# A change to a kernel

A Trainium2 kernel in Tile. Each change is traced through the code before it is run; then its result is given, and at the end why.

## The inputs

From the reference program:

~~~python
D_MODEL = 1024
BATCH = 1
SEQ = 1024
DEPTH = 1
D_INNER = 2 * D_MODEL
D_ATTN = D_INNER // 2
D_SSM = D_INNER - D_ATTN
SB_HEAD_DIM = 64
SB_HEADS = D_ATTN // SB_HEAD_DIM
SSM_HEAD_DIM = 64
SSM_HEADS = D_SSM // SSM_HEAD_DIM
SSM_GROUPS = 2
SSM_STATE = 128
CONV_WIDTH = 4
SSD_CHUNK = 128
Q_BLOCK = 128
NORM_EPS = 1e-6
D_XBC = D_SSM + 2 * SSM_GROUPS * SSM_STATE
D_PROJ = 4 * D_ATTN + D_XBC + SSM_HEADS + D_SSM
DT_MIN = 1e-3
DT_MAX = 1e-1
kernel_name = "hybrid_stickbreak_ssd_layer"
_drawn_inputs = setup_inputs
def setup_inputs(seed: int = 0) -> dict:
    key = jax.random.key(seed)
    ks = jax.random.split(key, 16)
    f = jnp.float32
    nrm = jax.random.normal
    x = nrm(ks[0], (BATCH, SEQ, D_MODEL), f)
    c = nrm(ks[1], (BATCH, D_MODEL), f)
    w_ada = nrm(ks[2], (DEPTH, D_MODEL, 3 * D_MODEL), f) * D_MODEL ** -0.5
    b_ada = 0.02 * nrm(ks[3], (DEPTH, 3 * D_MODEL), f)
    norm_in_gain = 1.0 + 0.1 * nrm(ks[4], (DEPTH, D_MODEL), f)
    w_in = nrm(ks[5], (DEPTH, D_MODEL, D_PROJ), f) * D_MODEL ** -0.5
    conv_w = nrm(ks[6], (DEPTH, CONV_WIDTH, D_XBC), f) * CONV_WIDTH ** -0.5
    conv_b = 0.02 * nrm(ks[7], (DEPTH, D_XBC), f)
    dt0 = jnp.exp(jax.random.uniform(ks[8], (DEPTH, SSM_HEADS), f, math.log(DT_MIN), math.log(DT_MAX)))
    dt_bias = dt0 + jnp.log(-jnp.expm1(-dt0))
    a_log = jnp.log(jax.random.uniform(ks[9], (DEPTH, SSM_HEADS), f, 1.0, 16.0))
    d_skip = 1.0 + 0.1 * nrm(ks[10], (DEPTH, SSM_HEADS), f)
    sb_norm_gain = 1.0 + 0.1 * nrm(ks[11], (DEPTH, D_ATTN), f)
    ssm_norm_gain = 1.0 + 0.1 * nrm(ks[12], (DEPTH, D_SSM), f)
    w_out = nrm(ks[13], (DEPTH, D_INNER, D_MODEL), f) * D_INNER ** -0.5
    norm_f_gain = 1.0 + 0.1 * nrm(ks[14], (D_MODEL,), f)
    return {"x": x, "c": c, "w_ada": w_ada, "b_ada": b_ada, "norm_in_gain": norm_in_gain,
            "w_in": w_in, "conv_w": conv_w, "conv_b": conv_b, "dt_bias": dt_bias,
            "a_log": a_log, "d_skip": d_skip, "sb_norm_gain": sb_norm_gain,
            "ssm_norm_gain": ssm_norm_gain, "w_out": w_out, "norm_f_gain": norm_f_gain}
def setup_inputs(seed=0):
    import zlib
    import numpy as np
    out = dict(_drawn_inputs(seed))
    spreads = {}
    factors = {'conv_b': 7.982, 'd_skip': 4.35}
    for name, (base, spread) in spreads.items():
        noise = np.random.default_rng([zlib.crc32(name.encode()), seed]).standard_normal(out[name].shape)
        drawn = base * np.exp(spread * noise) if base else spread * noise
        out[name] = jnp.asarray(drawn.astype(out[name].dtype))
    for name, factor in factors.items():
        out[name] = (out[name] * factor).astype(out[name].dtype)
    return out
~~~

## The kernel

This version passes the check below. Lines that stand in the diff are not repeated here, as marked.

~~~python
from contextlib import ExitStack
import concourse.bass as bass
import concourse.tile as tile
from concourse import mybir
from concourse.masks import make_identity
from concourse._compat import with_exitstack
F32 = mybir.dt.float32
F32R = mybir.dt.float32r
AF = mybir.ActivationFunctionType
ALU = mybir.AluOpType
AX = mybir.AxisListType
P = 128
S = 1024
D = 1024
KT = 8
TB = 8
HALF = 512
DP = 6672
EPS = 1e-6
C_Q, C_K, C_V, C_Z, C_XBC, C_DT, C_ZS = 0, 1024, 2048, 3072, 4096, 5632, 5648
@with_exitstack
def hybrid_layer_kernel(
    ctx: ExitStack,
    tc: tile.TileContext,
    x: bass.AP,
    c: bass.AP,
    w_ada: bass.AP,
    b_ada: bass.AP,
    norm_in_gain: bass.AP,
    w_in: bass.AP,
    conv_w: bass.AP,
    conv_b: bass.AP,
    dt_bias: bass.AP,
    a_log: bass.AP,
    d_skip: bass.AP,
    sb_norm_gain: bass.AP,
    ssm_norm_gain: bass.AP,
    w_out: bass.AP,
    norm_f_gain: bass.AP,
    out: bass.AP,
):
    nc = tc.nc
    V, A, G, T, SP = nc.vector, nc.scalar, nc.gpsimd, nc.tensor, nc.sync
    cp = ctx.enter_context(tc.tile_pool(name="cp", bufs=1))
    hp = ctx.enter_context(tc.tile_pool(name="hp", bufs=1))
    wp = ctx.enter_context(tc.tile_pool(name="wp", bufs=2))
    sp = ctx.enter_context(tc.tile_pool(name="sp", bufs=2))
    dr = ctx.enter_context(tc.tile_pool(name="dr", bufs=1, space=bass.MemoryType.DRAM))
    pj = ctx.enter_context(tc.tile_pool(name="pj", bufs=3, space=bass.MemoryType.PSUM))
    pz = ctx.enter_context(tc.tile_pool(name="pz", bufs=2, space=bass.MemoryType.PSUM))
    pt = ctx.enter_context(tc.tile_pool(name="pt", bufs=2, space=bass.MemoryType.PSUM))
    pv = ctx.enter_context(tc.tile_pool(name="pv", bufs=1, space=bass.MemoryType.PSUM))
    uid = [0]
    def mk(pool, tag, shape, dtype=F32, bufs=None):
        uid[0] += 1
        kw = {} if bufs is None else {"bufs": bufs}
        return pool.tile(shape, dtype, tag=tag, name=f"{tag}_{uid[0]}", **kw)
    def const(name, shape, dtype=F32):
        return cp.tile(shape, dtype, tag=name, name=name)
    def big(dtype=F32):
# ... lines 61 to 79 stand in the diff
    A.dma_start(rows[8:24, :], b_ada[:, 0:2048].rearrange("o (k p) -> (o k) p", p=P))
    A.dma_start(rows[24:32, :], norm_in_gain.rearrange("o (k p) -> (o k) p", p=P))
    A.dma_start(rows[32:80, :], conv_w.rearrange("o t (k p) -> (o t k) p", p=P))
    A.dma_start(rows[80:92, :], conv_b.rearrange("o (k p) -> (o k) p", p=P))
    A.dma_start(rows[92:100, :], sb_norm_gain.rearrange("o (k p) -> (o k) p", p=P))
    A.dma_start(rows[100:108, :], ssm_norm_gain.rearrange("o (k p) -> (o k) p", p=P))
    dsk = const("dsk", [8, 2])
    A.dma_start(dsk, d_skip.rearrange("o (k e) -> (o k) e", e=2))
    dsk_rows = const("dsk_rows", [8, P])
    V.tensor_copy(dsk_rows.rearrange("k (e r) -> k e r", e=2),
                  dsk.unsqueeze(2).broadcast_to([8, 2, 64]))
    dtb = const("dtb", [P, 16])
# ... lines 92 to 97 stand in the diff
    V.tensor_copy(cols, pr[:, :P])
    pr = bank(pv, "pv")
    T.transpose(pr[:, :8], dsk_rows, ident[0:8, 0:8])
    dcol = const("dcol", [P, 8])
    V.tensor_copy(dcol, pr[:, :8])
    cw = const("cw", [P, 60])
    V.tensor_scalar_mul(cw, cols[:, 32:92], 0.5)
    cact = const("cact", [P, 8])
    A.activation(cact, cols[:, 0:8], AF.Tanh, scale=0.5)
    V.scalar_tensor_tensor(cact, cact, 1.0, cols[:, 0:8], op0=ALU.add, op1=ALU.mult)
    V.tensor_scalar_mul(cact, cact, 0.5)
# ... lines 109 to 178 stand in the diff
        for kh in range(2):
            raw, whi, wlo = wtile(F32, "raw"), wtile(F32R, "whi"), wtile(F32R, "wlo")
            rv = raw[:, :4 * n].rearrange("p (k f) -> p k f", f=n)
            rs = slice(kh * HALF, (kh + 1) * HALF)
            SP.dma_start(rv[:, :, :256], w_in[0][rs, C_V + vc * 256:C_V + (vc + 1) * 256]
                         .rearrange("(k p) f -> p k f", p=P))
            if with_dt:
                SP.dma_start(rv[:, :, 256:272], w_in[0][rs, C_DT:C_DT + 16]
                             .rearrange("(k p) f -> p k f", p=P))
            split_w(raw[:, :4 * n], whi[:, :4 * n], wlo[:, :4 * n])
            wts.append((whi, wlo))
        for i in range(TB):
            ps = bank(pj, "pj")
            ts_ = slice(i * P, (i + 1) * P)
            for k in range(KT):
                whi, wlo = wts[k // 4]
                ws = slice((k % 4) * n, (k % 4 + 1) * n)
                T.matmul(ps[:, :n], h_hi[k][:, ts_], whi[:, ws], start=(k == 0), stop=False)
                T.matmul(ps[:, :n], h_hi[k][:, ts_], wlo[:, ws], start=False, stop=False)
                T.matmul(ps[:, :n], h_lo[k][:, ts_], whi[:, ws], start=False, stop=(k == KT - 1))
            for j in range(2):
# ... lines 200 to 210 stand in the diff
    V.scalar_tensor_tensor(ex, dt_f, -1.0, dt_f, op0=ALU.mult, op1=ALU.min)
    A.activation(ex, ex, AF.Exp)
    den = tmp3[:, 1, :]
    V.tensor_scalar_add(den, ex, 2.0)
    V.reciprocal(den, den)
    V.tensor_tensor(ex, ex, den, op=ALU.mult)
    usq = den
    V.tensor_tensor(usq, ex, ex, op=ALU.mult)
    ser = tmp3[:, 2, :]
    NT = 10
    V.tensor_scalar(ser, usq, 1.0 / (2 * NT + 1), 1.0 / (2 * NT - 1), op0=ALU.mult, op1=ALU.add)
    for n in range(NT - 2, -1, -1):
        V.tensor_tensor(ser, ser, usq, op=ALU.mult)
        V.tensor_scalar_add(ser, ser, 1.0 / (2 * n + 1))
    V.tensor_tensor(ser, ser, ex, op=ALU.mult)
    dt_t = const("dt_t", [P, TB, 16])
    dt_tf = dt_t.rearrange("p i h -> p (i h)")
    V.tensor_scalar(dt_tf, dt_f, 0.0, None, op0=ALU.max)
    V.scalar_tensor_tensor(dt_tf, ser, 2.0, dt_tf, op0=ALU.mult, op1=ALU.add)
    ld = const("ld", [P, TB, 16])
    ldf = ld.rearrange("p i h -> p (i h)")
    V.tensor_tensor(ld, dt_t, aneg.unsqueeze(1).broadcast_to([P, TB, 16]), op=ALU.mult)
    pr = bank(pt, "pt")
    T.matmul(pr[:, 0:P], tri, ldf, start=True, stop=True)
    T.matmul(pr[:, P:2 * P], trigt, ldf, start=True, stop=True)
    T.matmul(pr[:, 2 * P:3 * P], ldf, tri, start=True, stop=True)
    acum = const("acum", [P, TB, 16])
    V.tensor_copy(acum.rearrange("p i h -> p (i h)"), pr[:, 0:P])
    dte = const("dte", [P, TB, 16])
    A.activation(dte.rearrange("p i h -> p (i h)"), pr[:, P:2 * P], AF.Exp)
    acT = mk(sp, "cbm", [P, 2, P], bufs=2)[:, 0, :]
# ... lines 242 to 273 stand in the diff
            ts_ = slice(ch * P, (ch + 1) * P)
            abc = mk(sp, "be", [P, 8, P], bufs=3)
            r0 = ch * 16 + 8 * g
            A.dma_start(abc, acT_d[r0:r0 + 8, :].unsqueeze(0).broadcast_to([P, 8, P]))
            m = mk(sp, "at", [P, 8, P], bufs=2)
            for h in range(8):
                V.tensor_scalar(m[:, h, :], abc[:, h, :], acum[:, ch, 8 * g + h:8 * g + h + 1], 0.0,
                                op0=ALU.subtract, op1=ALU.min)
            A.activation(m, m, AF.Exp)
            A.activation(abc, abc, AF.Exp)
            cd = mk(sp, "cd", [P, 8], bufs=2)
            V.tensor_copy(cd, abc[:, :, P - 1])
            pc = bank(pt, "pt")
            T.matmul(pc[:, 0:P], Bt[:, ts_], Ct[:, ts_], start=True, stop=True)
            T.transpose(pc[:, P:2 * P], Bt[:, ts_], ident)
            cbm = mk(sp, "cbm", [P, 2, P], bufs=2)
            V.tensor_tensor(cbm[:, 0, :], pc[:, 0:P], tri, op=ALU.mult)
            V.tensor_copy(cbm[:, 1, :], pc[:, P:2 * P])
            V.tensor_tensor(m, m, cbm[:, 0:1, :].broadcast_to([P, 8, P]), op=ALU.mult)
            px = bank(pt, "pt")
            for j in range(4):
                T.transpose(px[:, j * P:(j + 1) * P], xs[4 * g + j][:, ts_], ident)
            xd = mk(sp, "yo", [P, 2, 8, 64], bufs=2)
            V.tensor_tensor(xd[:, 0], px.rearrange("p (h r) -> p h r", r=64),
                            dt_t[:, ch, hs].unsqueeze(2).broadcast_to([P, 8, 64]), op=ALU.mult)
            py = bank(pz, "pz")
            if ch > 0:
                G.tensor_tensor(abc, abc, Ct[:, ts_].unsqueeze(1).broadcast_to([P, 8, P]), op=ALU.mult)
            for j in range(4):
                for e in range(2):
                    h = 2 * j + e
                    po = py[64 * e:64 * e + 64, j * P:(j + 1) * P]
                    T.matmul(po, xd[:, 0, h, :], m[:, h, :], start=True, stop=(ch == 0))
                if ch > 0:
                    for e in range(2):
                        h = 2 * j + e
                        po = py[64 * e:64 * e + 64, j * P:(j + 1) * P]
                        T.matmul(po, st[:, h, :], abc[:, h, :], start=False, stop=True)
            for j in range(4):
                jj = 4 * g + j
                V.scalar_tensor_tensor(xs[jj][:, ts_], xs[jj][:, ts_], dcol[:, jj:jj + 1],
                                       py[:, j * P:(j + 1) * P], op0=ALU.mult, op1=ALU.add)
            if ch < TB - 1:
                G.tensor_tensor(xd[:, 1], xd[:, 0],
                                dte[:, ch, hs].unsqueeze(2).broadcast_to([P, 8, 64]), op=ALU.mult)
                pst = bank(pv, "pv")
                T.matmul(pst, cbm[:, 1, :], xd[:, 1].rearrange("p h r -> p (h r)"), start=True, stop=True)
                nst = mk(sp, "st", [P, 8, 64], bufs=2)
                psv = pst.rearrange("p (h r) -> p h r", r=64)
                if ch == 0:
                    V.tensor_copy(nst, psv)
                else:
# ... lines 326 to 333 stand in the diff
            A.activation(th[:, sl], ps[b], AF.Tanh, scale=0.5)
            V.scalar_tensor_tensor(th[:, sl], th[:, sl], 1.0, ps[b], op0=ALU.add, op1=ALU.mult)
        V.tensor_tensor(xs[j], xs[j], th, op=ALU.mult)
        SP.dma_start(u_d[j], xs[j])
        if j == 0:
            A.activation(sq_s, xs[j], AF.Square)
        else:
# ... lines 341 to 350 stand in the diff
            T.matmul(pr_[:, i:i + 1], sq[:, i * P:(i + 1) * P], ones[:, 0:1], start=True, stop=True)
        r = const(name, [P, TB])
# ... lines 353 to 369 stand in the diff
            sl = slice(b * HALF, (b + 1) * HALF)
            for e in range(2):
                lo, hi = 64 * e, 64 * e + 64
                ol, oh = 64 * (1 - e), 64 * (1 - e) + 64
# ... lines 374 to 380 stand in the diff
        for b in range(2):
            sl = slice(b * HALF, (b + 1) * HALF)
            for e in range(2):
# ... lines 384 to 440 stand in the diff
            else:
                sq = mk(sp, "th", [P, S], bufs=1)
                A.activation(sq[:, sl], pav, AF.Square)
# ... lines 444 to 490 stand in the diff
            for n, (y, w) in enumerate(((yh, w_h[k]), (yh, w_l[k]), (yl, w_h[k]))):
# ... lines 492 to 526 stand in the diff
        A.activation(sq, r, AF.Square, accum_out=fs[:, i:i + 1])
        A.activation(fs[:, i:i + 1], fs[:, i:i + 1], AF.Sqrt, scale=1.0 / D, bias=eps_t[:, 0:1])
        V.reciprocal(fs[:, i:i + 1], fs[:, i:i + 1])
        V.scalar_tensor_tensor(r, r, fs[:, i:i + 1], gf_b, op0=ALU.mult, op1=ALU.mult)
        SP.dma_start(out[0, i * P:(i + 1) * P, :], r)
_INS = ["x", "c", "w_ada", "b_ada", "norm_in_gain", "w_in", "conv_w", "conv_b", "dt_bias", "a_log",
        "d_skip", "sb_norm_gain", "ssm_norm_gain", "w_out", "norm_f_gain"]
_OUTS = [((1, S, D), "float32")]
def kernel(**inputs):
    import numpy as _np
    import concourse.bacc as _bacc
    import concourse.tile as _tile
    from concourse import mybir as _mybir
    from concourse.bass_utils import run_bass_kernel_spmd as _run
    nc = _bacc.Bacc("TRN2", target_bir_lowering=False, num_devices=1)
    arrays, args = {}, []
    for name in _INS:
        a = _np.ascontiguousarray(inputs[name])
        arrays[f"in_{name}_dram"] = a
        args.append(nc.dram_tensor(f"in_{name}_dram", a.shape, _mybir.dt.from_np(a.dtype), kind="ExternalInput").ap())
    for i, (shape, dtype) in enumerate(_OUTS):
        dt = _mybir.dt.from_np(_np.dtype(dtype))
        args.append(nc.dram_tensor(f"out_{i}_dram", shape, dt, kind="ExternalOutput").ap())
    with _tile.TileContext(nc) as tc:
        hybrid_layer_kernel(tc, *args)
    r = _run(nc, [arrays], core_ids=[0])
    got = tuple(r.results[0][f"out_{i}_dram"] for i in range(len(_OUTS)))
    return got[0]
~~~

## The check

Each version is built for the chip and then run in the instruction-level simulator with its race detector on. The run must end, and the outputs must be finite and agree with the reference within bounds. A version can fail by a data race, a semaphore race, a deadlock, NaN or inf, wrong values, a read of memory that it has not written, or a refusal by the build. The simulator fills memory that was never written with NaN and refuses most reads of bytes that still belong to an earlier tile. Tile gives a tile its slot at its first write; tiles of one tag take their slots in the order in which the code first writes them, while other ready work may be reordered; a deadlock over slots is found when the kernel is built.

## Change 1, to the kernel above

~~~diff
--- before.py
+++ after.py
@@ -61,19 +61,6 @@
         return mk(sp, "big", [P, S], dtype, bufs=8)
     def bank(pool, tag):
         return mk(pool, tag, [P, HALF])
-    ident = const("ident", [P, P])
-    make_identity(nc, ident)
-    ones = const("ones", [P, P])
-    G.memset(ones, 1.0)
-    tri = const("tri", [P, P])
-    G.affine_select(out=tri, in_=ones, compare_op=ALU.is_ge, fill=0.0, base=0,
-                    pattern=[[1, P]], channel_multiplier=-1)
-    trigt = const("trigt", [P, P])
-    G.affine_select(out=trigt, in_=ones, compare_op=ALU.is_gt, fill=0.0, base=0,
-                    pattern=[[-1, P]], channel_multiplier=1)
-    eps_t = const("eps_t", [P, 2])
-    G.memset(eps_t[:, 0:1], EPS)
-    G.memset(eps_t[:, 1:2], 4.0 * EPS)
     rows = mk(sp, "cbm", [P, 2, P], bufs=2)[:, 0, :]
     G.memset(rows, 0.0)
     A.dma_start(rows[0:8, :], c.rearrange("o (k p) -> (o k) p", p=P))
@@ -92,6 +79,19 @@
     A.dma_start(dtb, dt_bias.broadcast_to([P, 16]))
     alog = const("alog", [P, 16])
     A.dma_start(alog, a_log.broadcast_to([P, 16]))
+    ident = const("ident", [P, P])
+    make_identity(nc, ident)
+    ones = const("ones", [P, P])
+    G.memset(ones, 1.0)
+    tri = const("tri", [P, P])
+    G.affine_select(out=tri, in_=ones, compare_op=ALU.is_ge, fill=0.0, base=0,
+                    pattern=[[1, P]], channel_multiplier=-1)
+    trigt = const("trigt", [P, P])
+    G.affine_select(out=trigt, in_=ones, compare_op=ALU.is_gt, fill=0.0, base=0,
+                    pattern=[[-1, P]], channel_multiplier=1)
+    eps_t = const("eps_t", [P, 2])
+    G.memset(eps_t[:, 0:1], EPS)
+    G.memset(eps_t[:, 1:2], 4.0 * EPS)
     pr = bank(pv, "pv")
     T.transpose(pr[:, :P], rows, ident)
     cols = const("cols", [P, P])
@@ -109,70 +109,49 @@
     aneg = const("aneg", [P, 16])
     A.activation(aneg, alog, AF.Exp)
     V.tensor_scalar_mul(aneg, aneg, -1.0)
-    xt = []
-    ssq = const("ssq", [P, TB])
-    rstd = const("rstd", [P, TB])
-    for i in range(TB):
-        t = big()
-        SP.dma_start(t, x[0, i * P:(i + 1) * P, :])
-        xt.append(t)
-    for i in range(TB):
-        junk = mk(sp, "om", [P, 1028], bufs=2)
-        A.activation(junk[:, :S], xt[i], AF.Square, accum_out=ssq[:, i:i + 1])
-        A.activation(rstd[:, i:i + 1], ssq[:, i:i + 1], AF.Sqrt, scale=1.0 / D, bias=eps_t[:, 0:1])
-        V.reciprocal(rstd[:, i:i + 1], rstd[:, i:i + 1])
-        V.tensor_scalar_mul(xt[i], xt[i], rstd[:, i:i + 1])
-    shc = const("shc", [P, 8])
-    gsc = const("gsc", [P, 8])
-    h_hi, h_lo = [], []
-    for k in range(KT):
-        pa = bank(pv, "pv")
-        for s in range(2):
-            aw = mk(sp, "be", [P, KT, P], bufs=3)
-            SP.dma_start(aw, w_ada[0][:, s * D + k * P:s * D + (k + 1) * P]
-                         .rearrange("(k p) f -> p k f", p=P))
-            for kk in range(KT):
-                T.matmul(pa[:, s:s + 1], aw[:, kk, :], cact[:, kk:kk + 1],
-                         start=(kk == 0), stop=(kk == KT - 1))
-        V.tensor_tensor(shc[:, k:k + 1], pa[:, 0:1], cols[:, 8 + k:9 + k], op=ALU.add)
-        V.tensor_tensor(gsc[:, k:k + 1], pa[:, 1:2], cols[:, 16 + k:17 + k], op=ALU.add)
-        V.tensor_scalar(gsc[:, k:k + 1], gsc[:, k:k + 1], 1.0, cols[:, 24 + k:25 + k],
-                        op0=ALU.add, op1=ALU.mult)
-        hh = hp.tile([P, S], F32R, tag=f"hh{k}", name=f"hh{k}")
-        hl = hp.tile([P, S], F32R, tag=f"hl{k}", name=f"hl{k}")
-        hf = mk(sp, "at", [P, S], bufs=2)
-        for hb in range(2):
-            ptt = bank(pt, "pt")
-            for q in range(4):
-                i = hb * 4 + q
-                T.transpose(ptt[:, q * P:(q + 1) * P], xt[i][:, k * P:(k + 1) * P], ident)
-            sl = slice(hb * HALF, (hb + 1) * HALF)
-            A.activation(hf[:, sl], ptt, AF.Identity, scale=gsc[:, k:k + 1], bias=shc[:, k:k + 1])
-        V.tensor_copy(hh, hf)
-        (V if k % 2 else G).tensor_tensor(hl, hf, hh.bitcast(F32), op=ALU.subtract)
-        h_hi.append(hh)
-        h_lo.append(hl)
+    def run(gen):
+        for _ in gen:
+            pass
+    def chain(*gens):
+        for g_ in gens:
+            yield from g_
+    def weave(*parts):
+        live = [[g_, tot, 0.0] for g_, tot in parts]
+        while live:
+            it = min(live, key=lambda z: z[2] / z[1])
+            try:
+                it[2] += next(it[0])
+            except StopIteration:
+                live.remove(it)
+    h_hi, h_lo = [None] * KT, [None] * KT
     def split_w(raw, hi_ap, lo_ap):
         A.copy(hi_ap, raw)
         G.tensor_tensor(lo_ap, raw, hi_ap.bitcast(F32), op=ALU.subtract)
     def wtile(dtype, tag):
         return mk(wp, tag, [P, 1088], dtype)
-    def inproj_f(col):
-        raw, whi, wlo = wtile(F32, "raw"), wtile(F32R, "whi"), wtile(F32R, "wlo")
+    def load_f(col):
+        raw = wtile(F32, "raw")
+        SP.dma_start(raw[:, :KT * P].rearrange("p (k f) -> p k f", f=P),
+                     w_in[0][:, col:col + P].rearrange("(k p) f -> p k f", p=P))
+        return raw
+    def split_f(raw):
         n = KT * P
-        SP.dma_start(raw[:, :n].rearrange("p (k f) -> p k f", f=P),
-                     w_in[0][:, col:col + P].rearrange("(k p) f -> p k f", p=P))
+        whi, wlo = wtile(F32R, "whi"), wtile(F32R, "wlo")
         split_w(raw[:, :n], whi[:, :n], wlo[:, :n])
+        return whi, wlo
+    def mm_f(ps, whi, wlo, k):
+        ws = slice(k * P, (k + 1) * P)
+        for n, (w, h) in enumerate(((whi, h_hi[k]), (whi, h_lo[k]), (wlo, h_hi[k]))):
+            for b in range(2):
+                T.matmul(ps[b], w[:, ws], h[:, b * HALF:(b + 1) * HALF],
+                         start=(k == 0 and n == 0), stop=(k == KT - 1 and n == 2))
+    def inproj_f(col, res):
+        whi, wlo = split_f(load_f(col))
         ps = [bank(pj, "pj"), bank(pj, "pj")]
         for k in range(KT):
-            ws = slice(k * P, (k + 1) * P)
-            for w, hs in ((whi, (h_hi[k], h_lo[k])), (wlo, (h_hi[k],))):
-                for hi_i, h in enumerate(hs):
-                    for b in range(2):
-                        T.matmul(ps[b], w[:, ws], h[:, b * HALF:(b + 1) * HALF],
-                                 start=(k == 0 and w is whi and hi_i == 0),
-                                 stop=(k == KT - 1 and w is wlo))
-        return ps
+            mm_f(ps, whi, wlo, k)
+            yield 1.3
+        res.append(ps)
     def inproj_v(vc, with_dt, v_tiles, dt_raw):
         n = 272 if with_dt else 256
         wts = []
@@ -200,11 +179,109 @@
                 A.copy(v_tiles[j][:, i * P:(i + 1) * P], ps[:, j * P:(j + 1) * P])
             if with_dt:
                 V.tensor_tensor(dt_raw[:, i, :], ps[:, 256:272], dtb, op=ALU.add)
+            yield 2.6
     def v_alloc():
         return [mk(sp, "v", [P, S], bufs=3) for _ in range(2)]
+    xt = []
+    ssq = const("ssq", [P, TB])
+    rstd = const("rstd", [P, TB])
+    for i in range(TB):
+        t = big()
+        SP.dma_start(t, x[0, i * P:(i + 1) * P, :])
+        xt.append(t)
+    def aw_tile(k, s):
+        n = 2 * k + s
+        if n < 8:
+            tag = f"h{'hl'[s]}{7 - k}"
+            return hp.tile([P, KT, P], F32, tag=tag, name=f"aw{n}")
+        tag, bufs = (("bc", 4), ("be", 3), ("bc", 4), ("be", 3), ("bc", 4), ("be", 3), ("bc", 4), ("v", 3))[n - 8]
+        return mk(sp, tag, [P, KT, P], bufs=bufs)
+    aws = []
+    first = []
+    for k in range(KT):
+        pair = []
+        for s in range(2):
+            aw = aw_tile(k, s)
+            SP.dma_start(aw, w_ada[0][:, s * D + k * P:s * D + (k + 1) * P]
+                         .rearrange("(k p) f -> p k f", p=P))
+            pair.append(aw)
+        aws.append(pair)
+        if k < 2:
+            first.append(load_f(C_XBC + (10 if k == 0 else 8) * P))
+    for i in range(TB):
+        junk = mk(sp, "om", [P, 1028], bufs=2)
+        A.activation(junk[:, :S], xt[i], AF.Square, accum_out=ssq[:, i:i + 1])
+        A.activation(rstd[:, i:i + 1], ssq[:, i:i + 1], AF.Sqrt, scale=1.0 / D, bias=eps_t[:, 0:1])
+        V.reciprocal(rstd[:, i:i + 1], rstd[:, i:i + 1])
+        V.tensor_scalar_mul(xt[i], xt[i], rstd[:, i:i + 1])
+    shc = const("shc", [P, 8])
+    gsc = const("gsc", [P, 8])
+    first = [split_f(r_) for r_ in first]
+    ps_c = [bank(pj, "pj"), bank(pj, "pj")]
+    ps_b = [bank(pj, "pj"), bank(pz, "pz")]
+    for k in range(KT):
+        pa = bank(pv, "pv")
+        for s in range(2):
+            for kk in range(KT):
+                T.matmul(pa[:, s:s + 1], aws[k][s][:, kk, :], cact[:, kk:kk + 1],
+                         start=(kk == 0), stop=(kk == KT - 1))
+        V.tensor_tensor(shc[:, k:k + 1], pa[:, 0:1], cols[:, 8 + k:9 + k], op=ALU.add)
+        V.tensor_tensor(gsc[:, k:k + 1], pa[:, 1:2], cols[:, 16 + k:17 + k], op=ALU.add)
+        V.tensor_scalar(gsc[:, k:k + 1], gsc[:, k:k + 1], 1.0, cols[:, 24 + k:25 + k],
+                        op0=ALU.add, op1=ALU.mult)
+        hh = hp.tile([P, S], F32R, tag=f"hh{k}", name=f"hh{k}")
+        hl = hp.tile([P, S], F32R, tag=f"hl{k}", name=f"hl{k}")
+        hf = mk(sp, "at", [P, S], bufs=2)
+        for hb in range(2):
+            ptt = bank(pt, "pt")
+            for q in range(4):
+                i = hb * 4 + q
+                T.transpose(ptt[:, q * P:(q + 1) * P], xt[i][:, k * P:(k + 1) * P], ident)
+            sl = slice(hb * HALF, (hb + 1) * HALF)
+            A.activation(hf[:, sl], ptt, AF.Identity, scale=gsc[:, k:k + 1], bias=shc[:, k:k + 1])
+        V.tensor_copy(hh, hf)
+        V.tensor_tensor(hl, hf, hh.bitcast(F32), op=ALU.subtract)
+        h_hi[k], h_lo[k] = hh, hl
+        mm_f(ps_c, *first[0], k)
+        mm_f(ps_b, *first[1], k)
+    def conv_post(j, ps, dst):
+        u = mk(sp, "om", [P, 1028], bufs=2)
+        G.memset(u[:, 0:3], 0.0)
+        for b in range(2):
+            A.copy(u[:, 3 + b * HALF:3 + (b + 1) * HALF], ps[b])
+        V.tensor_scalar(dst, u[:, 3:3 + S], cw[:, 36 + j:37 + j], cw[:, 48 + j:49 + j],
+                        op0=ALU.mult, op1=ALU.add)
+        for tap in range(2, -1, -1):
+            V.scalar_tensor_tensor(dst, u[:, tap:tap + S], cw[:, 12 * tap + j:12 * tap + j + 1],
+                                   dst, op0=ALU.mult, op1=ALU.add)
+        th = mk(sp, "th", [P, S], bufs=1)
+        A.activation(th, dst, AF.Tanh)
+        V.scalar_tensor_tensor(dst, th, 1.0, dst, op0=ALU.add, op1=ALU.mult)
+    def conv_tile(j, dst):
+        res = []
+        yield from inproj_f(C_XBC + j * P, res)
+        conv_post(j, res[0], dst)
+    u_d = dr.tile([KT, P, S], F32, tag="u_d", name="u_d")
+    y_d = dr.tile([KT, P, S], F32, tag="y_d", name="y_d")
+    sq_s = mk(sp, "sq", [P, S], bufs=1)
+    xs = [None] * 8
+    Cg, Bg = [None, None], [None, None]
+    Cg[0] = mk(sp, "bc", [P, S], bufs=4)
+    Bg[0] = mk(sp, "bc", [P, S], bufs=4)
+    conv_post(10, ps_c, Cg[0])
+    conv_post(8, ps_b, Bg[0])
     v_cur = v_alloc()
     dt_raw = const("dt_raw", [P, TB, 16])
-    inproj_v(0, True, v_cur, dt_raw)
+    run(inproj_v(0, True, v_cur, dt_raw))
+    def xs_tiles(js):
+        for j in js:
+            xs[j] = big()
+            yield from conv_tile(j, xs[j])
+    def bc_tiles(g):
+        Cg[g] = mk(sp, "bc", [P, S], bufs=4)
+        yield from conv_tile(10 + g, Cg[g])
+        Bg[g] = mk(sp, "bc", [P, S], bufs=4)
+        yield from conv_tile(8 + g, Bg[g])
     dt_f = dt_raw.rearrange("p i h -> p (i h)")
     tmp3 = mk(sp, "st", [P, 4, P], bufs=2)
     ex = tmp3[:, 0, :]
@@ -242,32 +319,9 @@
     V.tensor_copy(acT, pr[:, 2 * P:3 * P])
     acT_d = dr.tile([P, P], F32, tag="acT_d", name="acT_d")
     A.dma_start(acT_d, acT)
-    def conv_tile(j, dst):
-        ps = inproj_f(C_XBC + j * P)
-        u = mk(sp, "om", [P, 1028], bufs=2)
-        G.memset(u[:, 0:3], 0.0)
-        for b in range(2):
-            A.copy(u[:, 3 + b * HALF:3 + (b + 1) * HALF], ps[b])
-        V.tensor_scalar(dst, u[:, 3:3 + S], cw[:, 36 + j:37 + j], cw[:, 48 + j:49 + j],
-                        op0=ALU.mult, op1=ALU.add)
-        for tap in range(2, -1, -1):
-            V.scalar_tensor_tensor(dst, u[:, tap:tap + S], cw[:, 12 * tap + j:12 * tap + j + 1],
-                                   dst, op0=ALU.mult, op1=ALU.add)
-        th = mk(sp, "th", [P, S], bufs=1)
-        A.activation(th, dst, AF.Tanh)
-        V.scalar_tensor_tensor(dst, th, 1.0, dst, op0=ALU.add, op1=ALU.mult)
-    u_d = dr.tile([KT, P, S], F32, tag="u_d", name="u_d")
-    y_d = dr.tile([KT, P, S], F32, tag="y_d", name="y_d")
-    sq_s = mk(sp, "sq", [P, S], bufs=1)
-    xs = [None] * 8
+    run(xs_tiles(range(0, 4)))
     def ssd_group(g):
-        Ct = mk(sp, "bc", [P, S], bufs=4)
-        Bt = mk(sp, "bc", [P, S], bufs=4)
-        conv_tile(10 + g, Ct)
-        conv_tile(8 + g, Bt)
-        for j in range(4 * g, 4 * g + 4):
-            xs[j] = big()
-            conv_tile(j, xs[j])
+        Ct, Bt = Cg[g], Bg[g]
         st = None
         hs = slice(8 * g, 8 * g + 8)
         for ch in range(TB):
@@ -326,8 +380,11 @@
                     V.tensor_tensor(nst, st, cd.unsqueeze(2).broadcast_to([P, 8, 64]), op=ALU.mult)
                     V.tensor_tensor(nst, nst, psv, op=ALU.add)
                 st = nst
+            yield 3.4
     def gate_ssm(j):
-        ps = inproj_f(C_ZS + j * P)
+        res = []
+        yield from inproj_f(C_ZS + j * P, res)
+        ps = res[0]
         th = mk(sp, "th", [P, S], bufs=1)
         for b in range(2):
             sl = slice(b * HALF, (b + 1) * HALF)
@@ -341,10 +398,6 @@
             sq = mk(sp, "om", [P, 1028], bufs=2)
             A.activation(sq[:, :S], xs[j], AF.Square)
             G.tensor_tensor(sq_s, sq_s, sq[:, :S], op=ALU.add)
-    ssd_group(0)
-    ssd_group(1)
-    for j in range(8):
-        gate_ssm(j)
     def row_rstd(sq, eps_i, name):
         pr_ = bank(pt, "pt")
         for i in range(TB):
@@ -353,17 +406,18 @@
         A.activation(r, pr_[:, 0:TB], AF.Sqrt, scale=1.0 / D, bias=eps_t[:, eps_i:eps_i + 1])
         V.reciprocal(r, r)
         return r
-    r_s = row_rstd(sq_s, 1, "r_s")
-    sq_a = mk(sp, "sq", [P, S], bufs=1)
+    sq_a_box = []
     def chunks(w):
         if w <= 512:
             return [(0, max(w, 256))]
         if w == 640:
             return [(0, 384), (384, 256)]
         return [(0, 512), (512, w - 512)] if w != 768 else [(0, 512), (512, 256)]
-    def attn_pair(p, v_t):
+    def qkz(p, box):
         qs, k1 = [None, None], [None, None]
-        ps = inproj_f(C_Q + p * P)
+        res = []
+        yield from inproj_f(C_Q + p * P, res)
+        ps = res.pop()
         for e in range(2):
             qs[e] = big(F32R)
         for b in range(2):
@@ -374,7 +428,8 @@
                 A.copy(qs[e][lo:hi, sl], ps[b][lo:hi, :])
                 V.tensor_tensor(qs[e][ol:oh, sl], ps[b][lo:hi, :], qs[e][lo:hi, sl].bitcast(F32),
                                 op=ALU.subtract)
-        ps = inproj_f(C_K + p * P)
+        yield from inproj_f(C_K + p * P, res)
+        ps = res.pop()
         k2 = mk(sp, "bc", [P, S], F32R, bufs=4)
         for e in range(2):
             k1[e] = big(F32R)
@@ -384,57 +439,70 @@
                 lo, hi = 64 * e, 64 * e + 64
                 ol, oh = 64 * (1 - e), 64 * (1 - e) + 64
                 A.copy(k1[e][lo:hi, sl], ps[b][lo:hi, :])
-                A.copy(k1[e][ol:oh, sl], ps[b][lo:hi, :])
+                V.tensor_copy(k1[e][ol:oh, sl], ps[b][lo:hi, :])
                 V.tensor_tensor(k2[lo:hi, sl], ps[b][lo:hi, :], k1[e][lo:hi, sl].bitcast(F32),
                                 op=ALU.subtract)
-        ps = inproj_f(C_Z + p * P)
+        yield from inproj_f(C_Z + p * P, res)
+        ps = res.pop()
         zg = mk(sp, "bc", [P, S], bufs=4)
         for b in range(2):
             sl = slice(b * HALF, (b + 1) * HALF)
             A.activation(zg[:, sl], ps[b], AF.Tanh, scale=0.5)
             V.scalar_tensor_tensor(zg[:, sl], zg[:, sl], 1.0, ps[b], op0=ALU.add, op1=ALU.mult)
         V.tensor_scalar(zg, zg, cols[:, 92 + p:93 + p], 0.5, op0=ALU.mult, op1=ALU.mult)
+        box[p] = (qs, k1, k2, zg)
+    def attn_block(pav, qs, k1, k2, v_t, i, q):
+        W = (i + 1) * P
+        ats = []
+        for e in range(2):
+            lo, hi = 64 * e, 64 * e + 64
+            be = mk(sp, "be", [P, S], bufs=3)
+            om = mk(sp, "om", [P, 1028], bufs=2)
+            G.memset(om[:, W:W + 1], 1.0)
+            for (c0, cw_) in chunks(W):
+                pzt = bank(pz, "pz")
+                T.matmul(pzt[:, :cw_], qs[e][:, i * P:(i + 1) * P], k1[e][:, c0:c0 + cw_],
+                         start=True, stop=False)
+                T.matmul(pzt[:, :cw_], qs[e][lo:hi, i * P:(i + 1) * P], k2[lo:hi, c0:c0 + cw_],
+                         start=False, stop=True)
+                use = min(cw_, W - c0)
+                A.activation(be[:, c0:c0 + use], pzt[:, :use], AF.Sigmoid, scale=0.125)
+                A.activation(om[:, c0:c0 + use], pzt[:, :use], AF.Sigmoid, scale=-0.125)
+            G.affine_select(out=be[:, W - P:W], in_=be[:, W - P:W], compare_op=ALU.is_gt,
+                            fill=0.0, base=0, pattern=[[-1, P]], channel_multiplier=1)
+            G.affine_select(out=om[:, W - P:W], in_=om[:, W - P:W], compare_op=ALU.is_gt,
+                            fill=1.0, base=0, pattern=[[-1, P]], channel_multiplier=1)
+            omr = om[:, 0:W][:, ::-1]
+            V.tensor_tensor_scan(omr, omr, omr, 1.0, op0=ALU.mult, op1=ALU.bypass)
+            V.tensor_tensor(be[:, :W], be[:, :W], om[:, 1:W + 1], op=ALU.mult)
+            at = mk(sp, "at", [P, S], bufs=2)
+            for j0 in range(0, i + 1, 4):
+                j1 = min(i + 1, j0 + 4)
+                ptt = bank(pt, "pt")
+                for j in range(j0, j1):
+                    T.transpose(ptt[:, (j - j0) * P:(j - j0 + 1) * P], be[:, j * P:(j + 1) * P], ident)
+                if e == 0:
+                    A.copy(at[:, j0 * P:j1 * P], ptt[:, :(j1 - j0) * P])
+                else:
+                    V.tensor_copy(at[:, j0 * P:j1 * P], ptt[:, :(j1 - j0) * P])
+            ats.append(at)
+            yield 0.35 * (i + 1)
+        for j in range(i + 1):
+            for e in range(2):
+                T.matmul(pav[64 * e:64 * e + 64, q * P:(q + 1) * P],
+                         v_t[:, j * P + 64 * e:j * P + 64 * e + 64],
+                         ats[e][:, j * P:(j + 1) * P], start=(j == 0), stop=(j == i))
+        yield 0.001
+    def attn(p, box, v_t):
+        qs, k1, k2, zg = box.pop(p)
         yo = mk(sp, "yo", [P, S], bufs=2)
-        for hb in range(2):
+        if p == 0:
+            sq_a_box.append(mk(sp, "sq", [P, S], bufs=1))
+        sq_a = sq_a_box[0]
+        for hb in (1, 0):
             pav = bank(pv, "pv")
-            for q in range(4):
-                i = 4 * hb + q
-                W = (i + 1) * P
-                ats = []
-                for e in range(2):
-                    lo, hi = 64 * e, 64 * e + 64
-                    be = mk(sp, "be", [P, S], bufs=3)
-                    om = mk(sp, "om", [P, 1028], bufs=2)
-                    G.memset(om[:, W:W + 1], 1.0)
-                    for (c0, cw_) in chunks(W):
-                        pzt = bank(pz, "pz")
-                        T.matmul(pzt[:, :cw_], qs[e][:, i * P:(i + 1) * P], k1[e][:, c0:c0 + cw_],
-                                 start=True, stop=False)
-                        T.matmul(pzt[:, :cw_], qs[e][lo:hi, i * P:(i + 1) * P], k2[lo:hi, c0:c0 + cw_],
-                                 start=False, stop=True)
-                        use = min(cw_, W - c0)
-                        A.activation(be[:, c0:c0 + use], pzt[:, :use], AF.Sigmoid, scale=0.125)
-                        A.activation(om[:, c0:c0 + use], pzt[:, :use], AF.Sigmoid, scale=-0.125)
-                    G.affine_select(out=be[:, W - P:W], in_=be[:, W - P:W], compare_op=ALU.is_gt,
-                                    fill=0.0, base=0, pattern=[[-1, P]], channel_multiplier=1)
-                    G.affine_select(out=om[:, W - P:W], in_=om[:, W - P:W], compare_op=ALU.is_gt,
-                                    fill=1.0, base=0, pattern=[[-1, P]], channel_multiplier=1)
-                    omr = om[:, 0:W][:, ::-1]
-                    V.tensor_tensor_scan(omr, omr, omr, 1.0, op0=ALU.mult, op1=ALU.bypass)
-                    V.tensor_tensor(be[:, :W], be[:, :W], om[:, 1:W + 1], op=ALU.mult)
-                    at = mk(sp, "at", [P, S], bufs=2)
-                    for j0 in range(0, i + 1, 4):
-                        j1 = min(i + 1, j0 + 4)
-                        ptt = bank(pt, "pt")
-                        for j in range(j0, j1):
-                            T.transpose(ptt[:, (j - j0) * P:(j - j0 + 1) * P], be[:, j * P:(j + 1) * P], ident)
-                        A.copy(at[:, j0 * P:j1 * P], ptt[:, :(j1 - j0) * P])
-                    ats.append(at)
-                for j in range(i + 1):
-                    for e in range(2):
-                        T.matmul(pav[64 * e:64 * e + 64, q * P:(q + 1) * P],
-                                 v_t[:, j * P + 64 * e:j * P + 64 * e + 64],
-                                 ats[e][:, j * P:(j + 1) * P], start=(j == 0), stop=(j == i))
+            for q in (3, 2, 1, 0):
+                yield from attn_block(pav, qs, k1, k2, v_t, 4 * hb + q, q)
             sl = slice(hb * HALF, (hb + 1) * HALF)
             if p == 0:
                 A.activation(sq_a[:, sl], pav, AF.Square)
@@ -444,47 +512,46 @@
                 G.tensor_tensor(sq_a[:, sl], sq_a[:, sl], sq[:, sl], op=ALU.add)
             V.tensor_tensor(yo[:, sl], pav, zg[:, sl], op=ALU.mult)
         SP.dma_start(y_d[p], yo)
-    for p in range(8):
-        if p % 2 == 0 and p > 0:
-            v_cur = v_alloc()
-            inproj_v(p // 2, False, v_cur, None)
-        attn_pair(p, v_cur[p % 2])
-    gate_b = mk(sp, "v", [P, S], bufs=3)
-    gf_b = mk(sp, "v", [P, S], bufs=3)
-    SP.dma_start(gf_b, norm_f_gain.unsqueeze(0).broadcast_to([P, D]))
-    SP.dma_start(gate_b, b_ada[:, 2048:3072].broadcast_to([P, D]))
-    gacc = mk(sp, "th", [P, S], bufs=1)
-    for k in range(KT):
-        gw = mk(sp, "yo", [P, S], bufs=2)
-        SP.dma_start(gw, w_ada[0][k * P:(k + 1) * P, 2048:3072])
-        if k == 0:
-            V.tensor_scalar_mul(gacc, gw, cact[:, 0:1])
-        else:
-            V.scalar_tensor_tensor(gacc, gw, cact[:, k:k + 1], gacc, op0=ALU.mult, op1=ALU.add)
-    for b in range(2):
-        sl = slice(b * HALF, (b + 1) * HALF)
-        pg = bank(pt, "pt")
-        T.matmul(pg, ones, gacc[:, sl], start=True, stop=True)
-        V.tensor_tensor(gate_b[:, sl], pg, gate_b[:, sl], op=ALU.add)
-    r_a = row_rstd(sq_a, 0, "r_a")
-    t2_d = dr.tile([TB, P, D], F32, tag="t2_d", name="t2_d")
+    row = {}
+    def gate_row():
+        gate_b = mk(sp, "v", [P, S], bufs=3)
+        for k in range(KT):
+            gw = wtile(F32, "raw")
+            SP.dma_start(gw[:, :D], w_ada[0][k * P:(k + 1) * P, 2048:3072])
+            if k == 0:
+                V.tensor_scalar_mul(gate_b, gw[:, :D], cact[:, 0:1])
+            else:
+                V.scalar_tensor_tensor(gate_b, gw[:, :D], cact[:, k:k + 1], gate_b,
+                                       op0=ALU.mult, op1=ALU.add)
+            yield 0.3
+        gw = wtile(F32, "raw")
+        SP.dma_start(gw[0:1, :D], b_ada[:, 2048:3072])
+        V.tensor_tensor(gate_b[0:1, :], gate_b[0:1, :], gw[0:1, :D], op=ALU.add)
+        for b in range(2):
+            sl = slice(b * HALF, (b + 1) * HALF)
+            pg = bank(pj, "pj")
+            T.matmul(pg, ones, gate_b[:, sl], start=True, stop=True)
+            V.tensor_copy(gate_b[:, sl], pg)
+        yield 1.7
+        row["gate"] = gate_b
     def load_wout(base, hi_t, lo_t):
         for k in range(KT):
             raw = wtile(F32, "raw")
             SP.dma_start(raw[:, :D], w_out[0][base + k * P:base + (k + 1) * P, :])
-            split_w(raw[:, :D], hi_t[k], lo_t[k])
+            A.copy(hi_t[k], raw[:, :D])
+            (G if k % 2 else V).tensor_tensor(lo_t[k], raw[:, :D], hi_t[k].bitcast(F32), op=ALU.subtract)
     def load_y(src, i, gain):
-        yr = mk(sp, "be", [P, KT, P], bufs=3)
+        yr = mk(sp, "at", [P, KT, P], bufs=2) if gain is None else mk(sp, "big", [P, KT, P], bufs=8)
         SP.dma_start(yr, src[:, :, i * P:(i + 1) * P].rearrange("k p t -> p k t"))
         if gain is not None:
-            V.tensor_tensor(yr, yr, cols[:, gain:gain + 8].unsqueeze(2).broadcast_to([P, KT, P]), op=ALU.mult)
-        yh = mk(sp, "om", [P, 1028], F32R, bufs=2)[:, :S]
-        yl = mk(sp, "at", [P, S], F32R, bufs=2)
+            G.tensor_tensor(yr, yr, cols[:, gain:gain + 8].unsqueeze(2).broadcast_to([P, KT, P]), op=ALU.mult)
+        yh = wtile(F32R, "whi")[:, :S]
+        yl = wtile(F32R, "wlo")[:, :S]
         yf = yr.rearrange("p k t -> p (k t)")
         A.copy(yh, yf)
         V.tensor_tensor(yl, yf, yh.bitcast(F32), op=ALU.subtract)
         return yh, yl
-    def outproj(yh, yl, w_h, w_l):
+    def outproj(yh, yl, w_h, w_l, res):
         ps = [bank(pj, "pj"), bank(pj, "pj")]
         for k in range(KT):
             ks = slice(k * P, (k + 1) * P)
@@ -492,35 +559,66 @@
                 for b in range(2):
                     T.matmul(ps[b], y[:, ks], w[:, b * HALF:(b + 1) * HALF],
                              start=(k == 0 and n == 0), stop=(k == KT - 1 and n == 2))
-        return ps
-    wo_h = [hp.tile([P, S], F32R, tag=f"hh{k}", name=f"woh{k}") for k in range(KT)]
-    wo_l = [hp.tile([P, S], F32R, tag=f"hl{k}", name=f"wol{k}") for k in range(KT)]
-    load_wout(1024, wo_h, wo_l)
-    for i in range(TB):
-        yh, yl = load_y(u_d, i, 100)
-        ps = outproj(yh, yl, wo_h, wo_l)
-        xr = mk(sp, "bc", [P, S], bufs=4)
-        SP.dma_start(xr, x[0, i * P:(i + 1) * P, :])
-        t2 = mk(sp, "yo", [P, S], bufs=2)
-        for b in range(2):
-            sl = slice(b * HALF, (b + 1) * HALF)
-            V.scalar_tensor_tensor(t2[:, sl], ps[b], r_s[:, i:i + 1], gate_b[:, sl],
-                                   op0=ALU.mult, op1=ALU.mult)
-        G.tensor_tensor(t2, t2, xr, op=ALU.add)
-        SP.dma_start(t2_d[i], t2)
-    wa_h = [hp.tile([P, S], F32R, tag=f"hh{k}", name=f"wah{k}") for k in range(KT)]
-    wa_l = [hp.tile([P, S], F32R, tag=f"hl{k}", name=f"wal{k}") for k in range(KT)]
+            yield 1.3
+        res.append(ps)
+    t2_d = dr.tile([TB, P, D], F32, tag="t2_d", name="t2_d")
+    def out_ssm():
+        wo_h = [hp.tile([P, S], F32R, tag=f"hh{k}", name=f"woh{k}") for k in range(KT)]
+        wo_l = [hp.tile([P, S], F32R, tag=f"hl{k}", name=f"wol{k}") for k in range(KT)]
+        load_wout(1024, wo_h, wo_l)
+        for i in range(TB):
+            yh, yl = load_y(u_d, i, 100)
+            res = []
+            yield from outproj(yh, yl, wo_h, wo_l, res)
+            ps = res[0]
+            t2 = mk(sp, "bc", [P, S], bufs=4)
+            SP.dma_start(t2, x[0, i * P:(i + 1) * P, :])
+            t3 = mk(sp, "th", [P, S], bufs=1)
+            for b in range(2):
+                sl = slice(b * HALF, (b + 1) * HALF)
+                V.scalar_tensor_tensor(t3[:, sl], ps[b], r_s[:, i:i + 1], row["gate"][:, sl],
+                                       op0=ALU.mult, op1=ALU.mult)
+            G.tensor_tensor(t2, t2, t3, op=ALU.add)
+            SP.dma_start(t2_d[i], t2)
+    weave((ssd_group(0), 27.0), (chain(bc_tiles(1), xs_tiles(range(4, 8))), 62.0))
+    box = {}
+    weave((ssd_group(1), 27.0), (chain(*[gate_ssm(j) for j in range(4)], qkz(0, box)), 73.0))
+    weave((attn(0, box, v_cur[0]), 25.0), (chain(*[gate_ssm(j) for j in range(4, 8)], qkz(1, box)), 73.0))
+    r_s = row_rstd(sq_s, 1, "r_s")
+    for p in range(1, 8):
+        v_here = v_cur[p % 2]
+        parts = []
+        if p % 2 == 1 and p < 7:
+            v_cur = v_alloc()
+            parts.append(inproj_v((p + 1) // 2, False, v_cur, None))
+        if p < 7:
+            parts.append(qkz(p + 1, box))
+            tot = 31.0 * (1 + 0.66 * (len(parts) - 1))
+            if p == 6:
+                parts.append(gate_row())
+                tot += 4.0
+            weave((attn(p, box, v_here), 25.0), (chain(*parts), tot))
+        else:
+            weave((attn(p, box, v_here), 25.0), (out_ssm(), 83.0))
+    r_a = row_rstd(sq_a_box[0], 0, "r_a")
+    gf_b = mk(sp, "v", [P, S], bufs=3)
+    SP.dma_start(gf_b, norm_f_gain.unsqueeze(0).broadcast_to([P, D]))
+    slots = [("big", 8)] * 8 + [("bc", 4)] * 4 + [("be", 3)] * 3 + [("v", 3)]
+    wa = [mk(sp, t_, [P, S], F32R, bufs=n_) for t_, n_ in slots]
+    wa_h, wa_l = wa[0::2], wa[1::2]
     load_wout(0, wa_h, wa_l)
     fs = const("fs", [P, TB])
     for i in range(TB):
         yh, yl = load_y(y_d, i, None)
-        ps = outproj(yh, yl, wa_h, wa_l)
-        t2 = mk(sp, "bc", [P, S], bufs=4)
+        res = []
+        run(outproj(yh, yl, wa_h, wa_l, res))
+        ps = res[0]
+        t2 = mk(sp, "om", [P, 1028], bufs=2)[:, :S]
         SP.dma_start(t2, t2_d[i])
         r = mk(sp, "yo", [P, S], bufs=2)
         for b in range(2):
             sl = slice(b * HALF, (b + 1) * HALF)
-            V.scalar_tensor_tensor(r[:, sl], ps[b], r_a[:, i:i + 1], gate_b[:, sl],
+            V.scalar_tensor_tensor(r[:, sl], ps[b], r_a[:, i:i + 1], row["gate"][:, sl],
                                    op0=ALU.mult, op1=ALU.mult)
         V.tensor_tensor(r, r, t2, op=ALU.add)
         sq = mk(sp, "th", [P, S], bufs=1)
~~~

### Trace

1. Inventory, in diff order.
 - Constants (`ident`, `ones`, `tri`, `trigt`, `eps_t`) move below the row loads; tags unchanged.
 - `run`, `chain`, `weave` generators; `load_f`, `split_f`, `mm_f`, `inproj_f` as a generator; tags `raw`, `whi`, `wlo` (2 each), `pj` (3).
 - `aw_tile` puts 16 w_ada tiles into `hh4..7`, `hl4..7`, `bc`, `be`, `v`.
 - Two conv projections run inside the k loop, in `ps_c` (pj, pj) and `ps_b` (pj, pz).
 - `conv_post`, `xs_tiles`, `bc_tiles`; `ssd_group` reads `Cg`, `Bg`.
 - Gates and `r_s = row_rstd(sq_s, 1, "r_s")` move to the driver; `sq_a` moves into `attn`, tag `sq`, `bufs=1`.
 - `attn_pair` splits into `qkz`, `attn_block`, `attn`, with `hb` and `q` descending.
 - `gate_row`, `load_y`, `out_ssm` and the final stage take other tags (`raw`, `big`, `th`, `om` among them).

2. Moved constants: is anything read before its write? The first uses are `T.transpose(pr[:, :P], rows, ident)` and the later `eps_t` biases, all below the new place. The lines in between use `rows`, `dsk`, `dsk_rows`, `dtb`, `alog` only. Closed.

3. Do the `aw_tile` slots cycle? n = 0 gives `hh7`, n = 1 `hl7`, n = 6 `hh4`, n = 7 `hl4`. aw6 is read at k = 3 and `hh4` is first written at k = 4; aw0 is read at k = 0 and `hh7` is written at k = 7. n = 8..15 takes four `bc`, three `be` and one `v`, exactly within 4, 3 and 3, and these are empty then. Each tile is 8 × 128 × 4 = 4096 bytes, the size of the `[P, S]` tile under the same tag. No tile waits on a later one.

4. PSUM in the k loop: `ps_c` and `ps_b` hold three `pj` and one `pz`, `pa` the single `pv`, `ptt` the two `pt`. `pa` is released after its two adds, before the next k. Each accumulation owns its own bank: `start=(k == 0 and n == 0)` opens it once and `stop` comes at k = 7, n = 2. In `pa`, columns 0 and 1 form two groups, but the second opens after the first has closed, so the bit clearing that the Trainium skill's page "PSUM — Partial Sum Buffer" describes spoils no open sum.

5. `big` slots: eight `xt`, then `xs[0..3]` and `xs[4..7]`, eight in all. `qkz(0)` wants four more, and `gate_ssm(0..3)` precede it in the chain and end the life of `xs[0..3]`. `qkz(1)` follows `gate_ssm(4..7)`. `qkz(2)` follows `attn(0)`. Enough slots.

6. `bc` and `v`: `Cg[0]`, `Bg[0]`, `Cg[1]`, `Bg[1]` fill four; `qkz(0)` takes k2 and zg after `ssd_group(0)` ends. For `v`, at p = 1 the tile of p = 0 is dead, one is live and two are new: three. At p = 6 two are live and `gate_b` makes three.

7. The tag `sq`. `sq_s = mk(sp, "sq", [P, S], bufs=1)` and `sq_a_box.append(mk(sp, "sq", [P, S], bufs=1))` share one slot. Writers of `sq_s`: `gate_ssm(0)` by `A.activation(sq_s, xs[j], AF.Square)`, then adds for j = 1..7. Its last reader is the matmul in `row_rstd(sq_s, 1, "r_s")`. Before the change that call stood above the creation of `sq_a`, so the slot was free by then.
 Now the driver runs `weave((ssd_group(1), 27.0), (chain(*[gate_ssm(j) for j in range(4)], ...` first, so `sq_s` takes the slot. Then comes `weave((attn(0, box, v_cur[0]), 25.0), ...`, and only after that weave `r_s = row_rstd(sq_s, 1, "r_s")`.
 In `attn(0)`, hb = 1 comes first: blocks i = 7, 6, 5, 4, cost 2 × 0.35 × (8+7+6+5) = 18.2, then `A.activation(sq_a[:, sl], pav, AF.Square)`, the first write of `sq_a`. It needs the slot of `sq_s`, which a release after every accessor of `sq_s` gives back, `row_rstd`'s matmul included.

8. Can reordering free it, with `row_rstd` hoisted past the waiting Square? By that point the chain has passed 0.73 × 73 ≈ 53, and four gates cost 4 × 8 × 1.3 = 41.6, so the writers of `sq_s` come earlier in code and may finish. What remains is `pr_ = bank(pt, "pt")` in `row_rstd`. It is a tile of tag `pt`, and tiles of a tag are first written in code order. It therefore comes after every `ptt` of `attn(0)`, those of hb = 0 (i = 3, 2, 1, 0) included.

9. Do the hb = 0 `ptt` tiles get written without `sq_a`? Block i = 3 makes two `at` tiles, filling both slots of `at`, and their release needs the `pav` matmuls of that block. That `pav` is a second tile of tag `pv`, `bufs=1`. The first `pav` is released only after its readers: the Square into `sq_a` and `V.tensor_tensor(yo[:, sl], pav, zg[:, sl], ...)`. The Square is waiting, so `pv` stays held.
 Block i = 2 then transposes e = 0 and e = 1 into the two `pt` banks; the copies out need new `at` tiles, which do not come. Both `pt` banks stay held. Block i = 1 gets no bank, nor does i = 0, nor `pr_` behind them.

10. The ring: `sq_a` waits for the release of `sq_s`; that for `row_rstd`'s matmul; that for a `pt` bank behind hb = 0's; those for `at`; `at` for the second `pav`; that for the first `pav`; and it for the Square into `sq_a`. Does a second `sq` slot exist? Both calls print `bufs=1`. Could `sq_a` precede `sq_s`? `gate_ssm(0)` is in an earlier weave and first writes follow code order. The ring stands on every order.

11. Remaining places, briefly. The descending `hb` and `q` write the whole of `yo` before `SP.dma_start(y_d[p], yo)`. `gate_row` adds b_ada to partition 0 alone and the ones matmul sums the partitions, giving the sum plus b_ada in every row. `wo_h` takes `hh` after `qkz(7)` has ended. `load_y` for `u_d` takes `big` slots freed by `attn(6)`. `k1[e][ol:oh]` copied from `ps[b][lo:hi]` by V moves 64 partitions, as the subtract into `qs[e][ol:oh]` does. None of these is met before the ring.

12. Weighing: the slot ring over `sq`, `pt`, `at` and `pv` involves no timing and is found while the kernel is built, before any value exists. No earlier refusal showed in the printed lines. The expected failure is a deadlock.

Verdict before the run: it deadlocks (chance of passing: 4 in 100).

### Result

The version deadlocked.

~~~text
DeadlockException: Deadlock detected!
Tile sq_381_2964 (needed by I-3606, InstActivation from kernel.py::508) is waiting for a slot of tag 'sq' of pool 'sp' (bufs=1); all of that tag's slots are held by sq_70_631.
Tile pv_479_3608 (needed by I-3693, InstMatmult from kernel.py::492) is waiting for a slot of tag 'pv' of pool 'pv' (bufs=1); all of that tag's slots are held by pv_382_2965.
Tile at_493_3715 (needed by I-3720, InstTensorCopy from kernel.py::485) is waiting for a slot of tag 'at' of pool 'sp' (bufs=2); all of that tag's slots are held by at_483_3623, at_488_3668.
Tile pt_512_3809 (needed by I-3810, InstMatmult from kernel.py::483) is waiting for a slot of tag 'pt' of pool 'pt' (bufs=2); all of that tag's slots are held by pt_494_3716, pt_507_3771.
Tile be_523_3878 (needed by I-3884, InstActivation from kernel.py::469) is waiting for a slot of tag 'be' of pool 'sp' (bufs=3); all of that tag's slots are held by be_508_3794, be_513_3825, be_518_3860.
Tile whi_577_4295 (needed by I-4297, InstTensorCopy from kernel.py::128) is waiting for a slot of tag 'whi' of pool 'wp' (bufs=2); all of that tag's slots are held by whi_542_3956, whi_545_3962.
Tile pz_537_3931 (needed by I-3932, InstMatmult from kernel.py::464) is waiting for a slot of tag 'pz' of pool 'pz' (bufs=2); all of that tag's slots are held by pz_525_3881, pz_536_3926.
Tile raw_631_4631 (needed by I-4632, InstDMACopy from kernel.py::134) is waiting for a slot of tag 'raw' of pool 'wp' (bufs=2); all of that tag's slots are held by raw_576_4293, raw_604_4474.
Tile om_551_4049 (needed by I-4050, InstMemset from kernel.py::461) is waiting for a slot of tag 'om' of pool 'sp' (bufs=2); all of that tag's slots are held by om_524_3879, om_535_3924.
Tile v_531_3920 (needed by I-3993, InstTensorCopy from kernel.py::179) is waiting for a slot of tag 'v' of pool 'sp' (bufs=3); all of that tag's slots are held by v_530_3919, v_77_656, v_78_657.
[cut]
~~~

## Trying a fix

Steps 7 to 10 found it: sq_381_2964 waits for sq_70_631, pv_479_3608 for pv_382_2965, and the at and pt waits close the ring. The repair must place the `row_rstd(sq_s, ...)` code before `sq_a`'s first Square; a second 4096-byte slot would hardly fit SBUF.

~~~diff
--- before.py
+++ after.py
@@ -577,5 +577,5 @@
             for b in range(2):
                 sl = slice(b * HALF, (b + 1) * HALF)
-                V.scalar_tensor_tensor(t3[:, sl], ps[b], r_s[:, i:i + 1], row["gate"][:, sl],
+                V.scalar_tensor_tensor(t3[:, sl], ps[b], row["r_s"][:, i:i + 1], row["gate"][:, sl],
                                        op0=ALU.mult, op1=ALU.mult)
             G.tensor_tensor(t2, t2, t3, op=ALU.add)
@@ -584,6 +584,9 @@
     box = {}
     weave((ssd_group(1), 27.0), (chain(*[gate_ssm(j) for j in range(4)], qkz(0, box)), 73.0))
-    weave((attn(0, box, v_cur[0]), 25.0), (chain(*[gate_ssm(j) for j in range(4, 8)], qkz(1, box)), 73.0))
-    r_s = row_rstd(sq_s, 1, "r_s")
+    def ssm_rstd():
+        row["r_s"] = row_rstd(sq_s, 1, "r_s")
+        yield 0.001
+    weave((attn(0, box, v_cur[0]), 25.0),
+          (chain(*[gate_ssm(j) for j in range(4, 8)], ssm_rstd(), qkz(1, box)), 73.0))
     for p in range(1, 8):
         v_here = v_cur[p % 2]
~~~

The four gates end at 41.6 of 73, a share of 0.57, while `attn(0)` reaches its Square only past 18.2 of 25, 0.73. So `pr_` and the last read of `sq_s` precede block i = 4 in code, and no wait points forward. Tile counts and sizes stay unchanged. The order depends on these weights, and a later slot ring or a wrong value could have been hidden; the counts of `big`, `bc` and `v` speak against a ring. Chance of passing: 85 in 100.

The patched version passed the check.

The pass confirms that the ring is gone and the values hold; the patched version was not run on a chip. The patch cures the fault for the check and keeps every weave. `ssm_rstd` now stands before `qkz(1, box)` in the chain. The try's "must place" is too strict: by steps 8 to 10 the ring also needs `pr_` to stand behind the `ptt` tiles that wait in `attn(0)`, though no printed run tested another way of breaking it. The place of `ssm_rstd` before the Square depends on the weights 25.0 and 73.0. "would hardly fit SBUF" rests on no printed total, and no printed run tested it.

## Why change 1 failed

The rule that decides is the one stated with the check: a tile takes its slot at its first write, and first writes of one tag keep code order. So the one slot of `sq` can pass to `sq_a` only if the last reader of `sq_s` can finish without anything that the first write of `sq_a` holds up.

Before the change these lines were protected by their order: `r_s = row_rstd(sq_s, 1, "r_s")` stood above `sq_a = mk(sp, "sq", [P, S], bufs=1)`, with all of the attention below both.

On a chip. The build stops while the instructions are being ordered, so no program exists and nothing reaches a chip.

The trace in hindsight. Steps 7 to 10 decided it, and they hold. The 18.2 of step 7 (0.7 × 26), the 41.6 of step 8 (4 × 8 × 1.3) and its 0.73 × 73 ≈ 53 recount correctly, 18.2 of 25 being 0.73. The same shares put the gates' end, 41.6 of 73 or 0.57, ahead of the Square, which is the room that the patched version uses. The last sentence of step 11 is false: `qkz(0, box)`, with its copy into `k1[e][ol:oh]`, stands in the weave before `attn(0)`, so that place comes before the ring in code. The failing version computed no value at any of step 11's places. The patched version keeps them, apart from where `out_ssm` finds `r_s`, and its pass settles them for the check.

To carry over. When a reordering moves the last reader of a tile in a one-slot tag below the first write of that tag's next tile, check whether that reader also needs slots, such as PSUM banks, queued behind work that the waiting write holds up.
